# A change to a kernel

A Trainium2 kernel in raw Bass. Each change is traced through the code before it is run; then its result is given, and at the end why.

## The inputs

From the reference program:

~~~python
D_MODEL = 1024
BATCH = 1
SEQ = 1024
DEPTH = 2
DEC_BATCH = 8
DEC_SEQ = 8
PAST_LEN = 8192
PAGE_SIZE = 128
N_MIXERS = 2
N_POOL_LAYERS = (DEPTH + 1) // 2
N_GLA_LAYERS = DEPTH // 2
EXPAND = 2
D_INNER = EXPAND * D_MODEL
POOL_WINDOWS = (2, 4, 8, 16)
N_POOL_GROUPS = len(POOL_WINDOWS)
POOL_GROUP = D_INNER // N_POOL_GROUPS
POOL_BUF = max(POOL_WINDOWS) - 1
GLA_HEADS = 4
GLA_DK = D_MODEL // 2
GLA_DV = D_INNER
GLA_HK = GLA_DK // GLA_HEADS
GLA_HV = GLA_DV // GLA_HEADS
GLA_RANK = 16
GLA_GATE_NORM = 16.0
GLA_CHUNK = 32
GLA_IN = 2 * GLA_DK + 2 * GLA_DV + GLA_RANK
EPS = 1e-6
F32 = jnp.float32
kernel_name = 'hybrid_pool_gla_adaln_step'
_drawn_inputs = setup_inputs
def setup_inputs(seed: int = 0) -> dict:
    key = jax.random.key(seed)
    ks = jax.random.split(key, 20)
    nrm = lambda k, s, sc: jax.random.normal(k, s, F32) * sc
    return {
        'x_prompt': nrm(ks[0], (BATCH, SEQ, D_MODEL), 1.0),
        'x_sample': nrm(ks[1], (DEC_BATCH, DEC_SEQ, D_MODEL), 1.0),
        'c_prompt': nrm(ks[2], (BATCH, D_MODEL), 1.0),
        'c_sample': nrm(ks[3], (DEC_BATCH, D_MODEL), 1.0),
        'state_pool': nrm(ks[4], (N_POOL_LAYERS, DEC_BATCH, POOL_BUF, D_INNER), 1.0),
        'state_gla': nrm(ks[5], (N_GLA_LAYERS, DEC_BATCH, GLA_HEADS, GLA_HK, GLA_HV), 1.0),
        'ada_w': nrm(ks[6], (DEPTH, D_MODEL, 3 * D_MODEL), 0.5 * D_MODEL ** -0.5),
        'ada_b': nrm(ks[7], (DEPTH, 3 * D_MODEL), 0.02),
        'norm_g': 1.0 + nrm(ks[8], (DEPTH, D_MODEL), 0.02),
        'pool_w_in': nrm(ks[9], (N_POOL_LAYERS, D_MODEL, 2 * D_INNER), D_MODEL ** -0.5),
        'pool_w_grp': nrm(ks[10], (N_POOL_LAYERS, N_POOL_GROUPS, POOL_GROUP, POOL_GROUP), POOL_GROUP ** -0.5),
        'pool_scale': 1.0 + nrm(ks[11], (N_POOL_LAYERS, D_INNER), 0.02),
        'pool_w_out': nrm(ks[12], (N_POOL_LAYERS, D_INNER, D_MODEL), D_INNER ** -0.5),
        'gla_w_in': nrm(ks[13], (N_GLA_LAYERS, D_MODEL, GLA_IN), D_MODEL ** -0.5),
        'gla_w_gate_up': nrm(ks[14], (N_GLA_LAYERS, GLA_RANK, GLA_DK), GLA_RANK ** -0.5),
        'gla_b_gate': nrm(ks[15], (N_GLA_LAYERS, GLA_DK), 0.1),
        'gla_norm_g': 1.0 + nrm(ks[16], (N_GLA_LAYERS, GLA_DV), 0.02),
        'gla_w_out': nrm(ks[17], (N_GLA_LAYERS, GLA_DV, D_MODEL), GLA_DV ** -0.5),
        'final_g': 1.0 + nrm(ks[18], (D_MODEL,), 0.02),
    }
def setup_inputs(seed=0):
    import zlib
    import numpy as np
    out = dict(_drawn_inputs(seed))
    spreads = {}
    factors = {'pool_scale': 8.0, 'gla_norm_g': 8.0, 'final_g': 2.896}
    for name, (base, spread) in spreads.items():
        noise = np.random.default_rng([zlib.crc32(name.encode()), seed]).standard_normal(out[name].shape)
        drawn = base * np.exp(spread * noise) if base else spread * noise
        out[name] = __import__('jax').numpy.asarray(drawn.astype(out[name].dtype))
    for name, factor in factors.items():
        out[name] = (out[name] * factor).astype(out[name].dtype)
    return out
~~~

## The kernel

This version passes the check below. Parts that the changes do not touch are left out, as marked.

~~~python
import concourse.bass as bass
from concourse import mybir
from contextlib import ExitStack
P = 128
D = 1024
DI = 2048
KD = D // P
NG = 4
GW = DI // NG
KG = GW // P
TP = 1024
NB = 8
TS = 8
NS = NB * TS
T = TP + NS
BUF = 15
SEG = BUF + TS
WE = BUF + TP + NB * SEG
# ... lines 19 to 26 left out
NT = [(0, 364), (364, 362), (726, 362)]
# ... lines 28 to 38 left out
MINIS = 11
# ... lines 40 to 42 left out
        self.unit, self.slot, self.names, self.after = {}, {}, [], []
        self.set, self.place, self.in_set = [], [], [0, 0]
# ... lines 45 to 55 left out
def trunk(nc, x_prompt, x_sample, c_prompt, c_sample, state_pool, state_gla, ada_w, ada_b, norm_g,
# ... lines 57 to 62 left out
    PP, GP = Plan(POOL_PLAN), Plan(GLA_PLAN)
    ctx = ExitStack()
    with ctx:
# ... lines 66 to 80 left out
        oT = sb("oT", [P, KG, T])
# ... lines 82 to 85 left out
        PQ = sb("PQ", [P, 2560])
        SZ = sb("SZ", [P, T])
# ... lines 88 to 104 left out
        S = sb("S", [P, GW])
# ... lines 106 to 142 left out
        ada0_gate = sb("ada0_gate", [P, 2, KD, 512], stack=start)
        start.close()
        a_hi = sb("a_hi", [P, KG, T], f32r)
        a_lo = sb("a_lo", [P, KG, T], f32r)
# ... lines 147 to 150 left out
        s1 = PQ[:, 0:WE]
        s2 = PQ[:, 1300:1300 + WE]
        vT = [PQ[:, 0:T], PQ[:, T:2 * T]]
        szT = [PQ[:, 0:T], PQ[:, T:2 * T], SZ[:], PQ[:, 0:T]]
        scaled = [SZ[:], PQ[:, T:2 * T]]
# ... lines 156 to 160 left out
        hto = [G[:, 0:TP], oT[:].rearrange("p k t -> p (k t)")[:, 3 * D:3 * D + TP]]
# ... lines 162 to 165 left out
        xrow = [G[:, 0:D], PQ[:, 0:D], PQ[:, 1300:1300 + D], SZ[:, 0:D],
                ada_stage[:].rearrange("p k n -> p (k n)")] + \
               [oT[:, i, 0:D] for i in range(KG)]
        x_order = (0, 1, 2, 3, 5, 6, 7, 8, 4)
        rstd = SZ
        vec_rows = ada_stage[0:NVEC, 0, :]
        c_rows = stage[0:NC_, 1, :]
        mod_rows = oT[:].rearrange("p k t -> p (k t)")[:, 0:3 * D]
        glT = PQ[:, 2 * T:2 * T + NT[0][1]]
# ... lines 175 to 181 left out
        def sem(name):
            return ctx.enter_context(nc.semaphore(name))
        c_loaded, vec_loaded, consts_ready = sem("c_loaded"), sem("vec_loaded"), sem("consts_ready")
        x_loaded = [sem(f"x_loaded{i}") for i in range(NSUP + 1)]
        ada0_loaded = [[sem(f"ada0_loaded{i}_{half}") for half in range(2)] for i in range(6)]
# ... lines 187 to 200 left out
        chain_v, chain_a, chain_p = sem("chain_v"), sem("chain_a"), sem("chain_p")
        yT_done, y_root, y_inverse, y_evac = sem("yT_done"), sem("y_root"), sem("y_inverse"), sem("y_evac")
        y_sums, g_rows_loaded, y_stored = sem("y_sums"), sem("g_rows_loaded"), sem("y_stored")
        class Stream:
            def __init__(self, tag):
                self.w_loaded = [sem(f"{tag}_w_loaded{i}") for i in range(2)]
                self.hi_done = sem(f"{tag}_hi_done")
                self.lo_done = sem(f"{tag}_lo_done")
                self.unit_done = sem(f"{tag}_unit_done")
                self.evac = [sem(f"{tag}_evac{i}") for i in range(2)]
                self.act_ready = sem(f"{tag}_gated")
        L0, L1 = Stream("pool"), Stream("gla")
# ... lines 213 to 218 stand in the diff
        wup_loaded, sp_ready, lg_ready = sem("wup_loaded"), sem("sp_ready"), sem("lg_ready")
        dec_ready = sem("dec_ready")
        kp_zero, kp_exp, kp_ready = sem("kp_zero"), sem("kp_exp"), sem("kp_ready")
        qd_arg, qd_exp, qd_ready = sem("qd_arg"), sem("qd_exp"), sem("qd_ready")
        qs_exp, qs_ready, ks_exp, ks_ready = sem("qs_exp"), sem("qs_ready"), sem("ks_exp"), sem("ks_ready")
# ... lines 224 to 246 left out
        def split_slot(lay, plan, eng, g, j):
            before = plan.after[j - 2] if j >= 2 else plan.after[j - 2] - plan.units
            eng.wait_ge(lay.unit_done, units(plan, g, before))
            eng.wait_ge(lay.w_loaded[j % 2], 16 * (plan.slots // 2) * g + 16 * (j // 2 + 1))
            nc.scalar.activation(w_hi[:, j % 2, :], stage[:, j % 2, :], ACT.Copy).then_inc(lay.hi_done, 1)
        def lo_slots(lay, plan, eng, g, j):
            eng.wait_ge(lay.hi_done, g * plan.slots + j + 1)
            nc.gpsimd.tensor_tensor(w_lo[:, j % 2, :], stage[:, j % 2, :], w_hi[:, j % 2, :].bitcast(f32),
                                    ALU.subtract).then_inc(lay.lo_done, 1)
        def slot_free(lay, plan, g, j, eng):
            wait_apart(eng, lay.lo_done, g * plan.slots + j + 1)
# ... lines 258 to 261 left out
        def rstd_out(act, r):
            for t, (n0, w) in enumerate(NT):
                act.wait_ge(x_rows_done, 3 * r + t + 1)
                nc.scalar.activation(rstd[:, n0:n0 + w], ps[1][:, t, 0:w], ACT.Copy).then_inc(x_rstd, 1)
        def squares_first(act):
            for i, s in enumerate(x_order):
# ... lines 268 to 279 left out
        def squares_between(act):
            for m in range(KD - 1):
# ... lines 282 to 285 left out
                if m == KD - 3:
                    act.wait_ge(L0.unit_done, 3 + NG * PP.units - 2)
                    split_slot(L1, GP, act, 0, 0)
        def squares_last(act):
            act.wait_ge(acc_done, KD - 3)
            for t, (n0, w) in enumerate(NT):
# ... lines 292 to 314 left out
        def rstd_diag(dve, r, diag):
# ... lines 316 to 320 left out
            for s0, s1 in diag_parts:
                nc.vector.tensor_tensor(diag[:, s0 * P:s1 * P].rearrange("p (s t) -> p s t", s=s1 - s0),
                                        ident[:].unsqueeze(1).broadcast_to([P, s1 - s0, P]),
                                        x_cols[:, s0:s1].unsqueeze(2).broadcast_to([P, s1 - s0, P]),
                                        ALU.mult).then_inc(x_diag, 1)
            nc.vector.tensor_scalar(diag[0:NS, TP:T], ident[0:NS, 0:NS], x_cols[0:NS, NSUP:NSUP + 1], None,
                                    ALU.mult).then_inc(x_diag, 1)
# ... lines 328 to 333 left out
        def h_vector(dve, r, mod, before):
            def low(k):
                dve.wait_ge(hhi_ready, KD * r + k + 1)
                nc.vector.scalar_tensor_tensor(
                    out=h_lo[:, k, 0:TP], in0=ht[(k // 2) % 2], scalar=mod[:, k, 0:1],
                    in1=h_hi[:, k, 0:TP].bitcast(f32), op0=ALU.add, op1=ALU.subtract).then_inc(h_ready, 1)
            def scaled_x(k):
# ... lines 341 to 350 left out
                else:
                    nc.vector.scalar_tensor_tensor(out=dst, in0=xT[:, k, 0:TP], scalar=mod[:, 8 + k, 0:1],
                                                   in1=rstd[:, 0:TP], op0=ALU.mult, op1=ALU.mult).then_inc(ht_ready, 1)
            def samples(n):
# ... lines 355 to 362 left out
                nc.vector.tensor_tensor(h4, x_s, r_s, ALU.mult).then_inc(hs_ready, 1)
                dve.wait_ge(hs_ready, done + 1)
                nc.vector.tensor_tensor(h4, h4, a_s, ALU.mult).then_inc(hs_ready, 1)
                dve.wait_ge(hs_ready, done + 2)
                nc.vector.tensor_tensor(h4, h4, sh_s, ALU.add).then_inc(hs_ready, 1)
            def samples_low(n):
                k0, k1 = hs_parts[n]
                dve.wait_ge(hshi_ready, 2 * r + n + 1)
                nc.vector.tensor_tensor(h_lo[:, k0:k1, TP:T], hs[:, k0:k1, :], h_hi[:, k0:k1, TP:T].bitcast(f32),
                                        ALU.subtract).then_inc(hs_low_ready, 1)
            for k in range(0, KD, 2):
                if k in before:
                    before[k]()
# ... lines 376 to 381 left out
        def h_pool(pool, r, k0, k1):
            for k in range(k0 + 1, k1, 2):
                pool.wait_ge(hfull_ready, 4 * r + k // 2 + 1)
                nc.gpsimd.tensor_tensor(h_lo[:, k, 0:TP], hto[(k // 2) % 2], h_hi[:, k, 0:TP].bitcast(f32),
                                        ALU.subtract).then_inc(h_odd_ready, 1)
        def h_scalar(act, r, mod, before):
            for k in range(KD):
                if k in before:
                    before[k]()
# ... lines 391 to 400 left out
        def h_piece(pe, lay, plan, r, name, ks, ahead=None):
            u = plan.unit[name]
            if ks[0] == 0:
                set_ready(pe, lay, plan, 0, u)
                slot_ready(pe, lay, plan, 0, name)
            for k in ks:
# ... lines 407 to 409 left out
                last = product_step(plan.slot[name] % 2, plan.set[u], k, KD, w8, h_hi, h_lo, (0, 1))
            for k in ks:
                pe.wait_ge(hs_low_ready, 2 * r + k // 4 + 1)
                last = product_step(plan.slot[name] % 2, plan.set[u], k, KD, w8, h_hi, h_lo, (2,))
            if ks[-1] == KD - 1:
                last.then_inc(lay.unit_done, 1)
        def mod_finish(dve, r, mod, k0, k1):
            g_b = vecT[:, V_NG + 8 * r + k0:V_NG + 8 * r + k1].unsqueeze(2).broadcast_to([P, k1 - k0, NC_])
            nc.vector.scalar_tensor_tensor(out=mod[:, 8 + k0:8 + k1, :], in0=mod[:, 8 + k0:8 + k1, :], scalar=1.0,
                                           in1=g_b, op0=ALU.add, op1=ALU.mult).then_inc(mod_ready, 1)
        def product_step(p, u, k, kt, weight, act_hi, act_lo, parts=(0, 1, 2)):
            for pas, (w, a) in enumerate(((w_hi, act_hi), (w_hi, act_lo), (w_lo, act_hi))):
                for t in parts:
                    n0, width = NT[t]
                    last = nc.tensor.matmul(ps[u][:, t, 0:width], weight(w[:, p, :], k), a[:, k, n0:n0 + width],
                                            start=(k == 0 and pas == 0), stop=(k == kt - 1 and pas == 2))
            return last
        def product(pe, p, u, kt, weight, act_hi, act_lo, before_k=None):
            for k in range(kt):
                if before_k:
                    before_k(k)
                last = product_step(p, u, k, kt, weight, act_hi, act_lo)
            return last
        def w8(w, k):
            return w[:, k * P:(k + 1) * P]
        def w4(half):
            return lambda w, k: w[:, k * 256 + half * P:k * 256 + half * P + P]
        def slot_ready(pe, lay, plan, g, name):
            pe.wait_ge(lay.lo_done, g * plan.slots + plan.slot[name] + 3)
        def set_ready(pe, lay, plan, g, u):
            pe.wait_ge(lay.evac[plan.set[u]], g * plan.in_set[plan.set[u]] + plan.place[u] + 1)
        def project(pe, lay, plan, g, name, within={}):
            u = plan.unit[name]
            set_ready(pe, lay, plan, g, u)
# ... lines 444 to 456 stand in the diff
                m = int(name[1]) + half
                u = plan.unit[name] + half
                src = ps[plan.set[u]]
                dve.wait_ge(lay.unit_done, units(plan, g, u + 1))
                nc.vector.tensor_tensor(gs_tmp[:].rearrange("p (b t) -> p b t", b=NB),
                                        src[:, 2, N2P:N2P + NS].rearrange("p (b t) -> p b t", b=NB),
                                        mod[:, 16 + m, 1:NC_].unsqueeze(2).broadcast_to([P, NB, TS]),
                                        ALU.mult).then_inc(chain_v, 1)
                chain[0] += 1
                for t, n0, _, w in token_parts():
                    last = nc.vector.scalar_tensor_tensor(
                        out=xT[:, m, n0:n0 + w], in0=src[:, t, 0:w], scalar=mod[:, 16 + m, 0:1],
                        in1=xT[:, m, n0:n0 + w], op0=ALU.mult, op1=ALU.add)
                    if last_group and m == KD - 1 and t < 2:
                        last.then_inc(x_part, 1)
                last.then_inc(lay.evac[plan.set[u]], 1)
                dve.wait_ge(chain_v, chain[0])
                nc.vector.tensor_tensor(xT[:, m, TP:T], xT[:, m, TP:T], gs_tmp[:], ALU.add).then_inc(chain_v, 1)
                chain[0] += 1
# ... lines 476 to 481 stand in the diff
            nc.vector.tensor_tensor(oT[:, i, :], oT[:, i, :], SZ[:], ALU.mult).then_inc(chain_v, 1)
            chain[0] += 1
            dve.wait_ge(chain_v, chain[0])
            nc.vector.tensor_copy(a_hi[:, i, :], oT[:, i, :]).then_inc(chain_v, 1)
            chain[0] += 1
            dve.wait_ge(chain_v, chain[0])
            nc.vector.tensor_tensor(a_lo[:, i, :], oT[:, i, :], a_hi[:, i, :].bitcast(f32),
                                    ALU.subtract).then_inc(lay.act_ready, 1)
            dve.wait_ge(lay.act_ready, g * KG + i + 1)
        def add_head(dve, g, name, chain):
            for half in range(2):
                m = int(name[1]) + half
                u = GP.unit[name] + half
                src, row = ps[GP.set[u]], scaled[half]
                dve.wait_ge(L1.unit_done, units(GP, g, u + 1))
                nc.vector.tensor_tensor(row[:, TP:T].rearrange("p (b t) -> p b t", b=NB),
                                        src[:, 2, N2P:N2P + NS].rearrange("p (b t) -> p b t", b=NB),
                                        mods[1][:, 16 + m, 1:NC_].unsqueeze(2).broadcast_to([P, NB, TS]),
                                        ALU.mult).then_inc(chain_v, 1)
                chain[0] += 1
                for t, n0, _, w in token_parts():
                    last = nc.vector.scalar_tensor_tensor(
                        out=row[:, n0:n0 + w], in0=src[:, t, 0:w], scalar=mods[1][:, 16 + m, 0:1],
                        in1=rms_row[:, n0:n0 + w], op0=ALU.mult, op1=ALU.mult)
                dve.wait_ge(chain_v, chain[0])
                nc.vector.tensor_tensor(row[:, TP:T], row[:, TP:T], rms_row[:, TP:T], ALU.mult).then_inc(chain_v, 1)
                chain[0] += 1
                dve.wait_ge(chain_v, chain[0])
                nc.vector.tensor_tensor(xT[:, m, :], xT[:, m, :], row, ALU.add).then_inc(L1.evac[GP.set[u]], 1)
                dve.wait_ge(L1.evac[GP.set[u]], evacs(GP, g, u))
        def silu_out(act, lay, plan, g, i):
            u = plan.unit[f"Z{i}"]
            act.wait_ge(lay.unit_done, units(plan, g, u + 1))
            if i:
# ... lines 516 to 522 stand in the diff
        w_out1 = gla_w_out[0].rearrange("(q p) n -> p q n", p=P)
        w_grp = pool_w_grp[0].rearrange("g (k p) n -> p (g k) n", p=P)
        ada_v = [ada_w[i].rearrange("(k p) n -> p k n", p=P) for i in range(2)]
        hist_v = state_pool[0].rearrange("b r n -> (b r) n")
        def hist_cols(i):
            return ps[PP.set[PP.unit[f"U{i}"]]][:, 1, HIST:HIST + NB * BUF]
        block = ctx.enter_context(nc.Block())
        @block.sync
        def _(sp):
# ... lines 532 to 537 left out
            def load_ada0(i, q):
                dst = ada0[i] if i < 4 else ada0_gate[:, i - 4, :, :]
                for half in range(2):
                    k = slice(4 * half, 4 * half + 4)
                    sp.dma_start(dst[:, k, :], ada_v[0][:, k, q * 512:(q + 1) * 512])\
                        .then_inc(ada0_loaded[i][half], 16)
            def load_first(i):
                sp.dma_start(stage[:, i, :].rearrange("p (k n) -> p k n", k=KD), w_in0[:, :, i * P:(i + 1) * P])\
                    .then_inc(L0.w_loaded[i], 16)
# ... lines 547 to 556 left out
            def pool_loads(g, first):
                def load(j):
                    slot_free(L0, PP, g, j, sp)
# ... lines 560 to 565 left out
                    else:
                        src = (w_grp if name[0] == "G" else w_out0)[:, ds(g * KG, KG), i * P:(i + 2) * P]
                        dst = dst.rearrange("p (k n) -> p k n", k=KG)
                    sp.dma_start(dst, src).then_inc(L0.w_loaded[j % 2], 16)
                def load_ada(a, minis):
                    wait_apart(sp, mini_done, g * MINIS + minis + 1)
                    sp.dma_start(ada_stage[:], ada_v[1][:, :, ds(g * 6 * P + a * P, P)]).then_inc(ada_loaded, 16)
                def load_hist(i):
                    wait_apart(sp, hist_T, g * KG + i + 1)
                    sp.dma_start(hist[:, i % 2, :], hist_v[:, ds(g * GW + i * P, P)]).then_inc(hist_loaded[i % 2], 16)
                load_ada(0, 0)
                if not first:
                    load_hist(0)
                    load_hist(1)
                for j in range(2 if first else 0, PP.slots):
# ... lines 581 to 590 left out
            sp.wait_ge(mini_free, 1 + MINIS * NG)
# ... lines 592 to 594 left out
            for i in range(4):
                sp.sem_inc(s0_stored[i], 16)
            sp.sem_inc(S_stored, 16)
# ... lines 598 to 646 left out
            sp.wait_ge(L1.act_ready, KG * NG)
# ... lines 648 to 659 left out
        def _(pool):
# ... lines 661 to 705 left out
            pool.sem_inc(L0.lo_done, 2)
# ... lines 707 to 711 left out
            with pool.Fori(1, NG) as g:
                for j in range(PP.slots):
                    lo_slots(L0, PP, pool, g, j)
            pool.wait_ge(L0.lo_done, 2 + NG * PP.slots)
            pool.sem_inc(L1.lo_done, 2)
            pool.wait_ge(wgl_hi, 1)
            pool.tensor_tensor(w_gl_hl[:, :, RANK:2 * RANK], w_gl[:], w_gl_hl[:, :, 0:RANK].bitcast(f32),
                               ALU.subtract).then_inc(wgl_lo, 1)
# ... lines 720 to 723 left out
            def head(g, first):
                for j in range(2 if first else 0, GP.slot["Z1"] + 1):
                    lo_slots(L1, GP, pool, g, j)
                wait_apart(pool, L1.unit_done, units(GP, g, GP.unit["V0"] + 1))
                pool.memset(Kp[:], 0.0).then_inc(kp_zero, 1)
                def scale_kp(s):
                    pool.wait_ge(kp_exp, g * NSUP + s + 1)
                    for b in range(4):
                        last = pool.tensor_tensor(Kp[:, b, 0:CH * (b + 1)], Kp[:, b, 0:CH * (b + 1)],
                                                  kT[:, s * SUP:s * SUP + CH * (b + 1)], ALU.mult)
# ... lines 734 to 743 left out
                for s in range(NSUP + 1):
                    if s + 2 < NSUP:
                        scale_kp(s + 2)
                    if s == 1:
                        lo_slots(L1, GP, pool, g, GP.slot["Z2"])
                    if s == 5:
                        lo_slots(L1, GP, pool, g, GP.slot["Z3"])
                    if s == NSUP:
                        lo_slots(L1, GP, pool, g, GP.slot["O01"])
                    square_sum(s)
                for j in range(GP.slot["O23"], GP.slots):
# ... lines 755 to 760 left out
        def _(act):
# ... lines 762 to 775 left out
            def rows_out(i):
                act.wait_ge(mod_rows_done, i + 1)
                nc.scalar.activation(mod_rows[:, i * 512:(i + 1) * 512], X[i % 2], ACT.Copy)\
                    .then_inc(mod_rows_out, 1)
            def upper_rows():
                rows_out(2)
                rows_out(3)
                act.wait_ge(mod_ready, 2)
            rows_out(0)
            split_slot(L0, PP, act, 0, 0)
            rows_out(1)
            split_slot(L0, PP, act, 0, 1)
# ... lines 788 to 794 stand in the diff
            def pool_group(g, first):
                def u_out(i):
                    u = PP.unit[f"U{i}"]
                    act.wait_ge(L0.unit_done, units(PP, g, u + 1))
                    act.wait_ge(pooled, g * KG + i + 1)
                    seg = G[:, SE0:SE0 + NB * SEG].rearrange("p (b r) -> p b r", b=NB)
                    nc.scalar.activation(seg[:, :, 0:BUF], hist_cols(i).rearrange("p (b r) -> p b r", b=NB), ACT.Copy)
                    for t, n0, _, w in token_parts():
# ... lines 803 to 809 stand in the diff
                def ada_row(a, mini):
                    act.wait_ge(mini_done, g * MINIS + mini + 2)
                    if mini >= 6:
                        ada_out(a - 1)
                    nc.scalar.activation(mod_row[:], X[1][:, P:2 * P], ACT.Copy).then_inc(mini_free, 1)
                def ada_out(a):
# ... lines 816 to 818 left out
                def tail_store(i):
                    act.wait_ge(mini_done, g * MINIS + (1 + i) + 2)
# ... lines 821 to 824 left out
                    act.wait_ge(mini_free, g * MINIS + (1 + i) + 2)
# ... lines 826 to 829 left out
                if not first:
                    split_slot(L0, PP, act, g, 0)
                    split_slot(L0, PP, act, g, 1)
                def last_ada():
                    act.wait_ge(mini_done, g * MINIS + MINIS + 1)
                    ada_out(5).then_inc(mini_free, 1)
                extra = {0: lambda: ada_row(0, 0), 1: lambda: tail_store(0), 2: lambda: tail_store(1),
                         3: lambda: tail_store(2), 4: lambda: tail_store(3), 5: lambda: ada_row(1, 5),
                         6: lambda: ada_row(2, 6), 7: lambda: ada_row(3, 7), 8: lambda: ada_row(4, 8),
                         9: lambda: ada_row(5, 9), 10: last_ada}
# ... lines 840 to 845 stand in the diff
                        split_slot(L0, PP, act, g, j + 2)
                    if j in extra:
                        extra[j]()
            pool_group(0, True)
            with act.Fori(1, NG) as g:
                pool_group(g, False)
# ... lines 852 to 856 left out
            act.wait_ge(L0.unit_done, 3 + NG * PP.units)
# ... lines 858 to 863 left out
            def head(g, first):
                def copy_out(name, dst, scale=1.0, wait=None):
                    u = GP.unit[name]
                    act.wait_ge(L1.unit_done, units(GP, g, u + 1))
                    if wait:
                        wait()
                    for t, (n0, w) in enumerate(NT):
                        last = nc.scalar.activation(dst[:, n0:n0 + w], ps[GP.set[u]][:, t, 0:w], ACT.Copy, scale=scale)
                    last.then_inc(L1.evac[GP.set[u]], 1)
                if not first:
# ... lines 874 to 880 left out
                act.wait_ge(L1.unit_done, units(GP, g, u + 1))
                for t, (n0, w) in enumerate(NT):
                    last = nc.scalar.activation(L[:, n0:n0 + w], ps[GP.set[u]][:, t, 0:w], ACT.Identity,
                                                bias=vecT[:, ds(g + V_BG, 1)])
                last.then_inc(L1.evac[GP.set[u]], 1)
                act.wait_ge(L1.evac[GP.set[u]], evacs(GP, g, u))
                nc.scalar.activation(SZ[:], L[:], ACT.Abs).then_inc(chain_a, 1)
                act.wait_ge(chain_a, 1)
                nc.scalar.activation(SZ[:], SZ[:], ACT.Exp, scale=-1.0).then_inc(chain_a, 1)
                act.wait_ge(chain_a, 2)
                nc.scalar.activation(SZ[:], SZ[:], ACT.Ln, bias=1.0).then_inc(sp_ready, 1)
# ... lines 892 to 943 left out
                def gate_in(i):
                    u = GP.unit[f"Z{i}"]
                    act.wait_ge(L1.unit_done, units(GP, g, u + 1))
                    if i == 3:
                        act.wait_ge(gated, g * KG + 1)
                    for t, (n0, w) in enumerate(NT):
                        last = nc.scalar.activation(szT[i][:, n0:n0 + w], ps[GP.set[u]][:, t, 0:w], ACT.Silu)
                    last.then_inc(L1.evac[GP.set[u]], 1)
                def high(i):
                    act.wait_ge(gated, g * KG + i + 1)
                    nc.scalar.activation(a_hi[:, i, :], oT[:, i, :], ACT.Copy).then_inc(gated_hi, 1)
# ... lines 955 to 975 left out
                split_slot(L1, GP, act, g, GP.slot["O01"])
# ... lines 977 to 986 left out
                split_slot(L1, GP, act, g, GP.slot["O23"])
                high(3)
                u = GP.unit["NRM"]
                act.wait_ge(L1.unit_done, units(GP, g, u + 1))
                for t, (n0, w) in enumerate(NT):
                    last = nc.scalar.activation(rms_row[:, n0:n0 + w], ps[GP.set[u]][:, t, 0:w], ACT.Copy)
                last.then_inc(L1.evac[GP.set[u]], 1)
                for j in range(GP.slot["O45"], GP.slots):
# ... lines 995 to 1010 left out
        def _(dve):
            chain = [0]
            def link(ins):
                chain[0] += 1
                ins.then_inc(chain_v, 1)
                dve.wait_ge(chain_v, chain[0])
            def chain_restart():
                dve.wait_ge(chain_v, chain[0])
                dve.sem_clear(chain_v)
                chain[0] = 0
            for i, s in enumerate(x_order):
# ... lines 1022 to 1029 left out
            def mod_part(part, half, m):
                bias = vecT[:, V_ADAB + m:V_ADAB + m + 4].unsqueeze(2).broadcast_to([P, 4, NC_])
                c = half * 4 * NC_
# ... lines 1033 to 1042 left out
            def gates():
                dve.wait_ge(mod_done, 3)
                mod_part(2, 0, 16)
                mod_part(2, 1, 20).then_inc(gate_ready, 1)
                dve.wait_ge(gate_ready, 1)
            dve.wait_ge(hs_low_ready, 2)
            dve.wait_ge(h_odd_ready, 4)
# ... lines 1050 to 1063 stand in the diff
                            out=dst[:, lo:WE], in0=src[:, lo - sh:WE - sh],
# ... lines 1065 to 1071 stand in the diff
                    seg = src[:, SE0:SE0 + NB * SEG].rearrange("p (b r) -> p b r", b=NB)[:, :, BUF:SEG]
                    useg = G[:, SE0:SE0 + NB * SEG].rearrange("p (b r) -> p b r", b=NB)[:, :, BUF:SEG]
                    link(nc.vector.scalar_tensor_tensor(out=diff[:, TP:T].rearrange("p (b t) -> p b t", b=NB), in0=seg,
                                                        scalar=inv, in1=useg, op0=ALU.mult, op1=ALU.subtract))
                    link(nc.vector.tensor_tensor(diff[:, 0:16], src[:, BUF:BUF + 16],
                                                 cnt_inv[:].rearrange("p g t -> p (g t)")[:, ds(g * 16, 16)], ALU.mult))
                    nc.vector.tensor_tensor(diff[:, 0:16], diff[:, 0:16], G[:, BUF:BUF + 16],
                                            ALU.subtract).then_inc(pooled, 1)
                    dve.wait_ge(pooled, g * KG + i + 2)
                    link(nc.vector.tensor_copy(a_hi[:, i, :], diff))
                    nc.vector.tensor_tensor(a_lo[:, i, :], diff, a_hi[:, i, :].bitcast(f32),
                                            ALU.subtract).then_inc(diff_ready, 1)
                    dve.wait_ge(diff_ready, g * KG + i + 1)
                for i in range(KG):
                    if i in before:
                        before[i]()
                    pool_tile(i)
                for m in range(KG):
                    u = PP.unit["G01"] + m
                    dve.wait_ge(L0.unit_done, units(PP, g, u + 1))
                    for t, (n0, w) in enumerate(NT):
                        last = nc.vector.tensor_scalar(oT[:, m, n0:n0 + w], ps[PP.set[u]][:, t, 0:w],
                                                       vecT[:, ds(g * KG + (V_PS + m), 1)], None, ALU.mult)
                    last.then_inc(L0.evac[PP.set[u]], 1)
# ... lines 1096 to 1102 stand in the diff
                    dve.wait_ge(mini_free, 1 + MINIS * NG)
                    mod_finish(dve, 1, mods[1], 0, KD)
                    dve.wait_ge(mod_ready, 3)
                    for m in range(1, KD - 2):
# ... lines 1107 to 1113 stand in the diff
            rstd_diag(dve, 1, sum_diag)
            link(nc.vector.memset(gs_tmp[:], 0.0))
            dve.sem_inc(lg_ready, 1)
            h_vector(dve, 1, mods[1], {})
            for t, (n0, w) in enumerate(NT):
# ... lines 1119 to 1126 left out
            with dve.Fori(0, NG) as g:
                chain[0] = 0
                dve.wait_ge(sp_ready, g + 1)
                link(nc.vector.scalar_tensor_tensor(out=L[:], in0=L[:], scalar=0.0, in1=SZ[:], op0=ALU.min,
                                                    op1=ALU.subtract))
                link(nc.vector.tensor_scalar(L[:], L[:], 1.0 / 16.0, None, ALU.mult))
                for s in range(NSUP):
                    c = slice(s * SUP, (s + 1) * SUP)
                    nc.vector.tensor_tensor_scan(L[:, c], ones[:, 0:SUP], L[:, c], 0.0, ALU.mult, ALU.add)
                for b in range(NB):
                    c = slice(TP + b * TS, TP + (b + 1) * TS)
                    last = nc.vector.tensor_tensor_scan(L[:, c], ones[:, 0:TS], L[:, c], 0.0, ALU.mult, ALU.add)
                last.then_inc(lg_ready, 1)
                def v_rows(i):
                    u = GP.unit[f"VT{i}"]
                    dve.wait_ge(L1.unit_done, units(GP, g, u + 1))
                    for half in range(2):
                        nc.vector.tensor_copy(v[:, 4 * half:4 * half + 4, i * P:(i + 1) * P],
                                              ps[1][:, half, :].rearrange("p (s n) -> p s n", s=4))
                    link(nc.vector.tensor_copy(v_s[:, i * P:(i + 1) * P], ps[1][:, 2, 0:P]))
                    nc.vector.tensor_tensor(v_s[NS:P, i * P:(i + 1) * P], ps[1][NS:P, 2, 0:P],
                                            v_s[NS:P, i * P:(i + 1) * P].bitcast(f32), ALU.subtract)\
                        .then_inc(L1.evac[1], 1)
                def qd_args(s):
# ... lines 1151 to 1154 left out
                    nc.vector.tensor_tensor(qd[:, CH:SUP].rearrange("p (b t) -> p b t", b=3),
                                            L[:, c0 + CH:c0 + SUP].rearrange("p (b t) -> p b t", b=3),
                                            L[:, c0 + CH - 1:c0 + SUP - 1:CH].unsqueeze(2).broadcast_to([P, 3, CH]),
                                            ALU.subtract).then_inc(qd_arg, 1)
                def scale_qk(s):
                    c = slice(s * SUP, (s + 1) * SUP)
                    dve.wait_ge(qd_exp, g * NSUP + s + 1)
                    nc.vector.tensor_tensor(qd[:], qd[:], qT[:, c], ALU.mult).then_inc(qd_ready, 1)
                    dve.wait_ge(ks_exp, g * NSUP + s + 1)
                    nc.vector.tensor_tensor(ks[:], ks[:], kT[:, c], ALU.mult).then_inc(ks_ready, 1)
                def scale_qs(s):
                    dve.wait_ge(qs_exp, g * NSUP + s + 1)
                    nc.vector.tensor_tensor(qs[:], qs[:], qT[:, s * SUP:(s + 1) * SUP], ALU.mult).then_inc(qs_ready, 1)
# ... lines 1168 to 1173 left out
                def state(s):
# ... lines 1175 to 1178 left out
                    else:
                        dve.wait_ge(upd_done, g * NSUP + s + 1)
                        dve.wait_ge(S_ready, g * NSUP + s)
                        nc.vector.scalar_tensor_tensor(out=S[:], in0=S[:], scalar=dec[:, s:s + 1], in1=ps[1][:, 2, :],
                                                       op0=ALU.mult, op1=ALU.add).then_inc(S_ready, 1)
                def ks_rows(b):
                    if b >= 1:
                        dve.wait_ge(smp_upd, g * NB + b)
                    link(nc.vector.tensor_scalar(ksm[:, 0, :], ksT_s[:], seq_rows[:, b:b + 1], None, ALU.mult))
                    nc.vector.scalar_tensor_tensor(out=ksm[:, 1, :], in0=ksT_s[:], scalar=seq_rows[:, b:b + 1],
                                                   in1=ksm[:, 0, :].bitcast(f32), op0=ALU.mult,
                                                   op1=ALU.subtract).then_inc(ksm_ready, 1)
                def sample_state(b):
                    dve.wait_ge(smp_upd, g * NB + b + 1)
                    nc.vector.scalar_tensor_tensor(
                        out=v[:, b, :], in0=v[:, b, :], scalar=dec[:, NSUP + b:NSUP + b + 1], in1=ps[1][:, 2, :],
                        op0=ALU.mult, op1=ALU.add).then_inc(s0_ready, 1)
                def gate_product(i):
                    u = GP.unit[f"Z{i}"]
                    dve.wait_ge(L1.evac[0], evacs(GP, g, u))
                    nc.vector.scalar_tensor_tensor(out=oT[:, i, :], in0=oT[:, i, :],
                                                   scalar=vecT[:, ds(g * KG + (V_GN + i), 1)], in1=szT[i],
                                                   op0=ALU.mult, op1=ALU.mult).then_inc(gated, 1)
                def low(i):
# ... lines 1203 to 1208 left out
                    dve.wait_ge(gated_hi, g * KG + i + 1)
                    nc.vector.tensor_tensor(a_lo[:, i, :], oT[:, i, :], a_hi[:, i, :].bitcast(f32),
                                            ALU.subtract).then_inc(L1.act_ready, 1)
# ... lines 1212 to 1215 left out
                nc.vector.tensor_tensor(ks_s[:].rearrange("p (b t) -> p b t", b=NB), l_end,
                                        L[:, TP:T].rearrange("p (b t) -> p b t", b=NB), ALU.subtract).then_inc(smp_arg, 1)
# ... lines 1218 to 1222 left out
                nc.vector.tensor_tensor(ks_s[:], ks_s[:], kT[:, TP:T], ALU.mult).then_inc(smp_ready, 1)
# ... lines 1224 to 1229 left out
                nc.vector.tensor_tensor(att_lo[:], att_s[:], att_hi[:].bitcast(f32),
                                        ALU.subtract).then_inc(smp_attr, 1)
# ... lines 1232 to 1251 left out
                dve.sem_inc(L1.evac[1], 1)
# ... lines 1253 to 1261 left out
                nc.vector.tensor_scalar(rms_diag[0:NS, TP:T], ident[0:NS, 0:NS], rms_cols[0:NS, NSUP:NSUP + 1], None,
                                        ALU.mult).then_inc(odiag_ready, 1)
# ... lines 1264 to 1270 left out
                dve.wait_ge(L1.evac[GP.set[u]], evacs(GP, g, u))
# ... lines 1272 to 1277 left out
            for s in range(NSUP + 1):
# ... lines 1279 to 1282 left out
                nc.vector.scalar_tensor_tensor(out=y_rows[0:n, s, :], in0=ps_y[s % 3][0:n].rearrange("p a n -> p (a n)"),
                                               scalar=y_rms[0:n, s:s + 1], in1=g_rows[0:n, :], op0=ALU.mult,
                                               op1=ALU.mult).then_inc(y_evac, 1)
        @block.tensor
        def _(pe):
# ... lines 1288 to 1293 left out
            for i, s in enumerate(x_order):
# ... lines 1295 to 1307 left out
            pe.sem_inc(mini_done, 1)
            pe.sem_inc(hist_T, 2)
# ... lines 1310 to 1320 left out
            def mod_project(i):
                if i >= 2:
                    pe.wait_ge(mod_ready, i // 2)
                    pe.wait_ge(mod_rows_out, i - 1)
                src = ada0[i] if i < 4 else ada0_gate[:, i - 4]
                for k in range(KD):
                    if k % 4 == 0:
                        pe.wait_ge(ada0_loaded[i][k // 4], 16)
                    rows = slice(CG * (k % 4), CG * (k % 4) + CG)
                    last = nc.tensor.matmul(X[i % 2][rows, :], csT[:, k * NC_:k * NC_ + CG], src[:, k, :], start=(k < 4),
                                            stop=(k >= 4))
                last.then_inc(mod_rows_done, 1)
            pe.sem_inc(L0.unit_done, 3)
            def start_sets(lay):
                pe.sem_inc(lay.evac[0], 1)
                pe.sem_inc(lay.evac[1], 1)
            start_sets(L0)
            pe.sem_inc(L1.unit_done, 3)
# ... lines 1339 to 1343 left out
            def piece(name, ks):
                h_piece(pe, L0, PP, 0, name, ks, lambda: hist_mini(0, int(name[1])))
            mod_project(0)
            mod_project(1)
            mod_turn(0)
            mod_turn(1).then_inc(mod_done, 1)
            mod_project(2)
# ... lines 1351 to 1353 left out
            mod_project(3)
            piece("U1", (1,))
            mod_turn(2)
            mod_turn(3).then_inc(mod_done, 1)
            piece("U0", (2, 3))
            piece("U1", (2, 3))
            piece("U0", (4, 5))
            mod_project(4)
            piece("U0", (6, 7))
            piece("U1", (4, 5))
            mod_project(5)
            piece("U1", (6, 7))
            mod_turn(4)
            mod_turn(5).then_inc(mod_done, 1)
            def pool_products(g, first):
                def ada_turn():
                    return nc.tensor.matmul(X[1][:, 2 * P:2 * P + NC_], mod_row[:], sel[:], start=True, stop=True)
                def ada_mini(a, mini):
                    wait_apart(pe, mini_free, g * MINIS + mini + 1)
# ... lines 1373 to 1375 left out
                    for k in range(KD):
                        rows = slice(CG * (k % 4), CG * (k % 4) + CG)
                        last = nc.tensor.matmul(X[1][rows, P:2 * P], csT[:, k * NC_:k * NC_ + CG], ada_stage[:, k, :], start=(k < 4),
                                                stop=(k >= 4))
                    last.then_inc(mini_done, 1)
                def tail_mini(i):
                    u = PP.unit[f"U{i}"]
                    wait_apart(pe, L0.evac[PP.set[u]], evacs(PP, g, u))
                    wait_apart(pe, mini_free, g * MINIS + (1 + i) + 1)
                    if i == 0:
                        ada_turn()
                    nc.tensor.transpose(X[1][0:NS + BUF, 0:P], tail[:], ident[:]).then_inc(mini_done, 1)
                if first:
                    ada_mini(0, 0)
                for name in PP.names[2 if first else 0:]:
                    if name[0] == "U":
                        i = int(name[1])
                        within = {0: lambda: hist_mini(g, i)}
                        if first:
                            within[4] = lambda: tail_mini(i - 2)
                        project(pe, L0, PP, g, name, within)
                    elif name[0] == "Z":
# ... lines 1398 to 1403 stand in the diff
                    if j == 0:
                        ada_mini(0, 0)
                    if (3 if first else 1) <= j <= 4:
                        tail_mini(j - 1)
                    if 5 <= j <= 9:
                        ada_mini(j - 4, j)
                    if j == 10:
                        wait_apart(pe, mini_free, g * MINIS + MINIS)
                        ada_turn().then_inc(mini_done, 1)
# ... lines 1413 to 1429 left out
            for t, (n0, width) in enumerate(NT):
                if t == 2:
                    pe.wait_ge(L1.evac[0], evacs(GP, 0, GP.unit["Q"]))
                for k in range(KD):
                    for pas, a in enumerate((h_hi, h_lo)):
                        last = nc.tensor.matmul(gl_out[t][0:2 * RANK, 0:width], w_gl_hl[:, k, :], a[:, k, n0:n0 + width],
# ... lines 1436 to 1438 left out
            def head(g, first):
                def v_transpose(i):
# ... lines 1441 to 1443 left out
                    pe.wait_ge(L1.evac[GP.set[src]], evacs(GP, g, src))
# ... lines 1445 to 1447 left out
                    for half in (slice(0, NS), slice(NS, P)):
                        last = nc.tensor.matmul(ps[GP.set[u]][half, 2, 0:P], vT[i % 2][:, TP:T], ident[:],
                                                start=True, stop=True)
                    last.then_inc(L1.unit_done, 1)
                def log_decay():
# ... lines 1453 to 1455 left out
                    for t, (n0, width) in enumerate(NT):
# ... lines 1457 to 1459 left out
                    last.then_inc(L1.unit_done, 1)
                filled = [0]
                def fill(n):
                    for f in range(filled[0], filled[0] + n):
# ... lines 1464 to 1468 left out
                        last = product_step(GP.slot[name] % 2, GP.set[u], k, KD, w8, h_hi, h_lo)
                        if k == KD - 1:
                            last.then_inc(L1.unit_done, 1)
# ... lines 1472 to 1521 left out
                def sample_inter(b0):
                    for b in (b0, b0 + 1):
                        pe.wait_ge(s0_loaded[b % 4], g * 32 + (b // 4) * 16 + 16)
                        first = b < 4
# ... lines 1526 to 1594 left out
                pe.sem_inc(L1.unit_done, 1)
# ... lines 1596 to 1603 left out
                last.then_inc(L1.unit_done, 1)
# ... lines 1605 to 1610 left out
                last.then_inc(L1.unit_done, 1)
# ... lines 1612 to 1647 left out
~~~

## The check

Each version is built for the chip and then run in the instruction-level simulator with its race detector on. The run must end, and the outputs must be finite and agree with the reference within bounds. A version can fail by a data race, a semaphore race, a deadlock, NaN or inf, wrong values, a read of memory that it has not written, or a refusal by the build. The simulator fills memory that was never written with NaN and refuses most reads of bytes that still belong to an earlier tile. The race detector takes semaphore waits and drains, with what follows from them, as order. Queue order serves between TensorE's matmuls and transposes, except in the row-tile case below; on another engine it does not order a compute instruction's write after an earlier compute instruction's read, whatever the distance. It also counts as data races, when nothing orders them, two engines on one PSUM bank and 32-partition quadrant, reads included; two matmuls from different row tiles of one tiling mode into one bank and quadrant; and two Pool instructions in which different Q7 cores both read or both write the same 16 partitions, the cores being counted from each operand's start partition. A wait on an engine's compute instruction covers its earlier compute instructions. Most reads of SBUF or PSUM bytes last written under another tensor's name are refused, padding included.

## Change 1, to the kernel above

~~~diff
--- before.py
+++ after.py
@@ -213,6 +213,7 @@
         ada_loaded, mini_done, mini_free = sem("ada_loaded"), sem("mini_done"), sem("mini_free")
         hist_loaded, hist_T = [sem("hist_loaded0"), sem("hist_loaded1")], sem("hist_T")
         pooled, diff_ready = sem("pooled"), sem("diff_ready")
+        silu_part, act_part = sem("silu_part"), sem("act_part")
         tail_stored = [sem("tail_stored0"), sem("tail_stored1")]
         wgl_loaded, wgl_hi, wgl_lo, gl_done, gl_ready = (sem("wgl_loaded"), sem("wgl_hi"), sem("wgl_lo"),
                                                           sem("gl_done"), sem("gl_ready"))
@@ -444,13 +445,23 @@
             slot_ready(pe, lay, plan, g, name)
             product(pe, plan.slot[name] % 2, plan.set[u], KD, w8, h_hi, h_lo,
                     before_k=lambda k: k in within and within[k]()).then_inc(lay.unit_done, 1)
-        def project_inner(pe, lay, plan, g, name, ready):
+        def project_inner(pe, lay, plan, g, name, ready, parts=None):
             for half in range(2):
                 u = plan.unit[name] + half
                 set_ready(pe, lay, plan, g, u)
                 if half == 0:
                     slot_ready(pe, lay, plan, g, name)
-                product(pe, plan.slot[name] % 2, plan.set[u], KG, w4(half), a_hi, a_lo,
+                p, c = plan.slot[name] % 2, plan.set[u]
+                if parts and half == 0:
+                    for k in range(KG - 1):
+                        pe.wait_ge(ready, g * KG + k + 1)
+                        product_step(p, c, k, KG, w4(half), a_hi, a_lo)
+                    for t in range(3):
+                        pe.wait_ge(parts, g * 3 + t + 1)
+                        last = product_step(p, c, KG - 1, KG, w4(half), a_hi, a_lo, (t,))
+                    last.then_inc(lay.unit_done, 1)
+                    continue
+                product(pe, p, c, KG, w4(half), a_hi, a_lo,
                         before_k=lambda k: pe.wait_ge(ready, g * KG + k + 1)).then_inc(lay.unit_done, 1)
         def add_branch(dve, lay, plan, g, name, mod, chain, last_group):
             for half in range(2):
@@ -476,6 +487,21 @@
                 dve.wait_ge(chain_v, chain[0])
                 if last_group:
                     dve.sem_inc(x_done, 1)
+        def gate_parts(dve, g, chain):
+            i = KG - 1
+            for t, (n0, w) in enumerate(NT):
+                c = slice(n0, n0 + w)
+                dve.wait_ge(silu_part, g * 3 + t + 1)
+                nc.vector.tensor_tensor(oT[:, i, c], oT[:, i, c], SZ[:, c], ALU.mult).then_inc(chain_v, 1)
+                chain[0] += 1
+                dve.wait_ge(chain_v, chain[0])
+                nc.vector.tensor_copy(a_hi[:, i, c], oT[:, i, c]).then_inc(chain_v, 1)
+                chain[0] += 1
+                dve.wait_ge(chain_v, chain[0])
+                nc.vector.tensor_tensor(a_lo[:, i, c], oT[:, i, c], a_hi[:, i, c].bitcast(f32),
+                                        ALU.subtract).then_inc(act_part, 1)
+            dve.wait_ge(act_part, g * 3 + 3)
+            dve.sem_inc(L0.act_ready, 1)
         def gate_tile(dve, lay, plan, g, i, chain):
             u = plan.unit[f"Z{i}"]
             dve.wait_ge(lay.evac[plan.set[u]], evacs(plan, g, u))
@@ -516,7 +542,13 @@
                 act.wait_ge(lay.act_ready, g * KG + i)
             for t, (n0, w) in enumerate(NT):
                 last = nc.scalar.activation(SZ[:, n0:n0 + w], ps[plan.set[u]][:, t, 0:w], ACT.Silu)
-            last.then_inc(lay.evac[plan.set[u]], 1)
+                if i == KG - 1:
+                    last.then_inc(silu_part, 1)
+            if i == KG - 1:
+                act.wait_ge(silu_part, g * 3 + 3)
+                act.sem_inc(lay.evac[plan.set[u]], 1)
+            else:
+                last.then_inc(lay.evac[plan.set[u]], 1)
         w_in0 = pool_w_in[0].rearrange("(k p) n -> p k n", p=P)
         w_in1 = gla_w_in[0].rearrange("(k p) n -> p k n", p=P)
         w_out0 = pool_w_out[0].rearrange("(q p) n -> p q n", p=P)
@@ -788,7 +820,6 @@
             act.wait_ge(mod_ready, 1)
             h_scalar(act, 0, mods[0], {4: upper_rows})
             rows_out(4)
-            rows_out(5)
             act.sem_inc(mini_free, 1)
             act.sem_inc(tail_stored[0], 32)
             act.sem_inc(tail_stored[1], 32)
@@ -803,7 +834,7 @@
                         nc.scalar.activation(G[:, BUF + n0:BUF + n0 + w], ps[PP.set[u]][:, t, 0:w], ACT.Copy)
                     smp = ps[PP.set[u]][:, 2, N2P:N2P + NS]
                     nc.scalar.activation(seg[:, :, BUF:SEG], smp.rearrange("p (b t) -> p b t", b=NB), ACT.Copy)
-                    act.wait_ge(mini_done, g * MINIS + (1 + i) + 1)
+                    act.wait_ge(mini_done, g * MINIS + (1 + i if i else 0) + 1)
                     nc.scalar.activation(tail[:, 0:NS], smp, ACT.Copy)
                     nc.scalar.activation(tail[:, NS:NS + BUF], ps[PP.set[u]][:, 2, N2P - BUF:N2P], ACT.Copy)\
                         .then_inc(L0.evac[PP.set[u]], 1)
@@ -840,6 +871,8 @@
                 for j, name in enumerate(PP.names):
                     if name[0] == "U":
                         u_out(int(name[1]))
+                    if first and j == 0:
+                        rows_out(5)
                     if name[0] == "Z":
                         silu_out(act, L0, PP, g, int(name[1]))
                     if j + 2 < PP.slots:
@@ -1050,14 +1083,14 @@
             link(nc.vector.memset(G[:, 0:BUF], 0.0))
             chain_restart()
             dve.sem_inc(pooled, 1)
-            def pool_group(g, last_group, before={}):
+            def pool_group(g, last_group, steps=3, before={}):
                 chain[0] = 0
                 def pool_tile(i):
                     u = PP.unit[f"U{i}"]
                     dve.wait_ge(L0.evac[PP.set[u]], evacs(PP, g, u))
                     link(nc.vector.tensor_tensor(s1[:, 1:WE], G[:, 1:WE], G[:, 0:WE - 1], ALU.add))
                     src, dst, have = s1, s2, 1
-                    for k in range(3):
+                    for k in range(steps):
                         sh = 2 << k
                         lo = have + sh
                         link(nc.vector.scalar_tensor_tensor(
@@ -1065,7 +1098,7 @@
                             scalar=win_on[:].rearrange("p g k -> p (g k)")[:, ds(g * 3 + k, 1)],
                             in1=src[:, lo:WE], op0=ALU.mult, op1=ALU.add))
                         src, dst, have = dst, src, lo
-                    diff = s1[:, 0:T]
+                    diff = (s1 if steps % 2 else s2)[:, 0:T]
                     inv = win_inv[:, ds(g, 1)]
                     nc.vector.scalar_tensor_tensor(out=diff[:, 0:TP], in0=src[:, BUF:BUF + TP], scalar=inv,
                                                    in1=G[:, BUF:BUF + TP], op0=ALU.mult, op1=ALU.subtract)
@@ -1096,7 +1129,10 @@
                 for i in range(KG):
                     if i == 0:
                         dve.wait_ge(L0.evac[PP.set[PP.unit["G23"] + 1]], evacs(PP, g, PP.unit["G23"] + 1))
-                    gate_tile(dve, L0, PP, g, i, chain)
+                    if i == KG - 1:
+                        gate_parts(dve, g, chain)
+                    else:
+                        gate_tile(dve, L0, PP, g, i, chain)
                 for name in ("O01", "O23", "O45"):
                     add_branch(dve, L0, PP, g, name, mods[0], chain, last_group)
                 if last_group:
@@ -1107,7 +1143,7 @@
                         add_squares(dve, m)
                 add_branch(dve, L0, PP, g, "O67", mods[0], chain, last_group)
                 chain_restart()
-            pool_group(0, False, {1: gates})
+            pool_group(0, False, 0, {1: gates})
             with dve.Fori(1, NG - 1) as g:
                 pool_group(g, False)
             pool_group(NG - 1, True)
@@ -1398,6 +1434,8 @@
                         project(pe, L0, PP, g, name)
                     elif name[0] == "G":
                         project_inner(pe, L0, PP, g, name, diff_ready)
+                    elif name == "O01":
+                        project_inner(pe, L0, PP, g, name, L0.act_ready, act_part)
                     else:
                         project_inner(pe, L0, PP, g, name, L0.act_ready)
                     j = PP.slot[name]
~~~

### Trace

1. The hunks in order.
 - New semaphores `silu_part` and `act_part`.
 - `project_inner` gains `parts`: for half 0 the last k step is split by token part.
 - `gate_parts` is new: it gates tile 3 of `oT`, `a_hi`, `a_lo` and `SZ` in three parts, then does `dve.sem_inc(L0.act_ready, 1)`.
 - `silu_out` for i = 3 increments `silu_part` per part, waits, then does `sem_inc` on `evac`.
 - `rows_out(5)` leaves the Act prologue (X[1], `mod_rows` in `oT`).
 - The `tail` wait in `u_out` for i = 0 falls from 2 to 1 at g = 0.
 - `rows_out(5)` reappears after `u_out(0)` of the first group.
 - `pool_group` gains `steps`, with `diff` chosen by parity; group 0 uses 0.
 - The DVE loop calls `gate_parts` for i = 3, and PE passes `act_part` for O01.

2. Semaphore counts for the parts, g = 0. Act makes `silu_part` 1, 2, 3; DVE waits `g * 3 + t + 1` = 1, 2, 3. DVE makes `act_part` 1, 2, 3; PE waits the same. At g = 3 the waits are 10, 11, 12 after 9 earlier increments. Each semaphore has one incrementing engine, and the numbers agree.

3. `act_ready`. Tiles 0 to 2 give 1, 2, 3 at g = 0. `gate_parts` waits `act_part` 3, then adds the fourth. Half 1 of O01 and the later O units wait `g * KG + k + 1` up to 4, and the increment exists. Half 0 waits only 1 to 3, then the parts. Every range of `a_hi[:, 3, c]` has a chain wait before the `a_lo` subtract carrying `act_part`, so PE reads both after they are written.

4. Could `SZ` be overwritten early? `silu_out(3)` waits `act_ready` g*4+3, after tile 2 read `SZ`. Z0 of the next group waits for its unit, which PE issues after O01 half 1 waited `act_ready` g*4+4. For `evac`, Act waits `silu_part` g*3+3 before its `sem_inc`, so the set is free only after the reads. Closed.

5. Accumulation in the split step. `product_step(..., (t,))` with k = 3 runs the three passes on bank t, with stop at k = 3, pas = 2. Start was given per bank at k = 0. Each bank holds one chain and gets the same additions.

6. `steps = 0`. `s1[:, 1:WE]` is the window-2 sum; src stays `s1`, and `diff` is `s2[:, 0:T]`, columns 1300 to 2387 of a 2560-wide `PQ`. Reads of src start at `BUF` = 15, so column 0 is not needed. With three steps src ends in `s2` and `diff` is `s1`, as before. POOL_WINDOWS[0] is 2, so group 0 needs no further doubling. Every `link` waits on `chain_v`, and the pair between is on disjoint columns. Values hold.

7. The `tail` wait. After mini m of group g, `mini_done` is g*11 + m + 2. The new wait g*11 + 1 is the last mini of the previous group, which follows transpose 3 of `tail`. For g = 0 it is the start value from `pe.sem_inc(mini_done, 1)`. `tail` is not overwritten under a reader.

8. Does the move of `rows_out(5)` deadlock? `u_out(0)` needs U0, finished by `piece("U0", (6, 7))` ahead of `mod_project(5)`, and `pooled` 1, which DVE gives before group 0. Neither needs `rows_out(5)`. The old wait of 2 would have needed `ada_mini(0, 0)`, which PE issues after `mod_turn(5)`; that is why it was lowered. DVE meets `gates` (`mod_done` 3) only before tile 1. No cycle.

9. X[1]. `act.sem_inc(mini_free, 1)` now precedes `rows_out(5)`, while `ada_mini(0, 0)` writes X[1] columns 128 to 255. PE issues it after `mod_turn(5)`, which turns the rows that `rows_out(5)` writes. The body of `mod_turn` is left out; it needs those rows, so a wait on them is the plausible order.

10. What else rested on the old place of `rows_out(5)`? It begins with `act.wait_ge(mod_rows_done, i + 1)`, that is 6, which covers the matmuls of `mod_project(5)`. Formerly every `u_out(0)` instruction followed it, hence so did the `evac` increment that DVE waits on in `pool_tile(0)`. `u_out(0)` also waited `mini_done` 2 before that increment, later still on PE. Both orders are gone for tile 0.

11. What does `mod_project(5)` read that DVE writes in tile 0? `src = ada0_gate[:, i - 4]`, so half 1 of `ada0_gate`. That tensor was taken from the `start` stack, then `start.close()`, then `a_hi` and `a_lo` are allocated. `ada0_gate` is 2*8*512*4 = 32768 bytes per partition; `a_hi` and `a_lo` are 4*1088*4 = 17408 bytes each, 34816 together. If they start where `ada0_gate` started, `a_hi[:, 0, :]` is bytes 0 to 4351, in half 0, and `a_lo[:, 0, :]` is bytes 17408 to 21759. Half 1 begins at 16384, so `a_lo` tile 0 covers bytes 1024 to 5375 of it: the weights of k = 0, 1 and 2 of `mod_project(5)`. Other tensors on `start` are in left-out lines and could shift this.

12. Is the write ordered by another route? Tile 0 waits `evac` of U0, then chain and `pooled` values of its own engine. `evac` now follows: `rows_out(4)` (`mod_rows_done` 5, covering `mod_project(4)` and half 0), U0's `unit_done`, `pooled`, and `mini_done` 1. On PE the order is `mod_project(4)`, U0 (6, 7), U1 (4, 5), `mod_project(5)`. None of these waits covers `mod_project(5)`. The earlier DVE waits `hs_low_ready` and `h_odd_ready` concern the h tiles. `gates` waits `mod_done` 3 but runs ahead of tile 1. So the write of `a_lo[:, 0, :]` and the PE read of `ada0_gate[:, 1]` have no order.

13. Correction to the scope of step 10: tile 1 onward is ordered by `gates`, so only tile 0 is exposed. With `steps` = 0, tile 0 also reaches its `a_lo` write three doublings sooner. The Trainium skill's architecture page says engines run in parallel and synchronize only through semaphores; nothing else separates these two.

14. `mod_rows` in `oT` columns 2560 to 3071 is written later than before. DVE first writes these columns of `oT` after G01, which needs `diff_ready` of tile 1, after `gates`. Ordered.

15. The gating in parts, the counts and the window shortcut hold. The forecast is a data race between DVE's first `a_lo` tile and the gate weights still being read by PE. It is visible to a detector on any schedule, with the exact overlap depending on unseen `start` allocations.

Verdict before the run: it fails with a data race (chance of passing: 22 in 100).

### Result

The version failed with a data race.

~~~text
RaceCondition: Single-core race (core 0)
WRITE(a_lo) without proper synchronization with prior op READ(ada0_gate) which is PE instruction #269, but this WRITE is only synchronized with PE instructions through #250.
Prior Instruction I-4369 :  PE Matmult wait:S[ada0_loaded5_0]>=16 out=[dt.float32@psX_set+512:[[1024, 32], [1, 512]]] in=[dt.float32@ada0_gate_set+4096:[[8192, 128], [1, 512]], dt.float32@csT_set:[[95, 128], [1, 32]]] start_tensor_calc=True stop_tensor_calc=False tile_size=(128, 32) tile_position=(0, 0) 
Current Instruction I-2701 : DVE TensorTensor wait:S[chain_v]>=4 out=[dt.float32r@a_lo_set:[[4352, 128], [1, 1088]]] in=[dt.float32@PQ_set+1300:[[2560, 128], [1, 1088]], dt.float32@a_hi_set:[[4352, 128], [1, 1088]]] op=AluOpType.subtract  update:S[diff_ready]++1
  Fi
~~~

## Trying a fix

Steps 11 and 12 found it: `WRITE(a_lo)` is I-2701, DVE's first tile; `READ(ada0_gate)` is PE #269, the k = 0 matmul of `mod_project(5)`, beyond the covered #250. DVE needs `mod_rows_done` 6, placed after the sums so that tile 0 still starts early.

~~~diff
--- before.py
+++ after.py
@@ -1112,4 +1112,6 @@
                                             ALU.subtract).then_inc(pooled, 1)
                     dve.wait_ge(pooled, g * KG + i + 2)
+                    if steps == 0 and i == 0:
+                        dve.wait_ge(mod_rows_done, 6)
                     link(nc.vector.tensor_copy(a_hi[:, i, :], diff))
                     nc.vector.tensor_tensor(a_lo[:, i, :], diff, a_hi[:, i, :].bitcast(f32),
~~~

`mod_project(5)` makes the sixth `mod_rows_done` increment on its last matmul, so the wait covers all its reads of `ada0_gate`, and both `a_hi` and `a_lo` of tile 0 come after it. PE reaches that point from `mod_ready` 2 and `rows_out(3)`, both ahead of tile 0, so no cycle appears. The remaining risk is a second order lost with `rows_out(5)`, in left-out lines such as `mod_turn`, or a fault in the gating parts. Chance of passing: 82 in 100.

The patched version passed the check.

The run confirms that a wait for `mod_rows_done` 6 closes the race, and that the moved `rows_out(5)` can stay; the patched version was not run on a chip. The patch cures the fault. Only tile 0 of group 0 waits; its `a_hi` copy is held too, whose overlap with half 1 no message showed. The wait could stand one line lower, just before the `a_lo` subtract, which is untested.

## Why change 1 failed

The deciding rule, in the Trainium skill's architecture page, is that engines synchronize only through semaphores. Memory reused after `start.close()` brings no order of its own.

Before the change, two waits that `u_out(0)` inherited or made protected the write: `mod_rows_done` 6 in `rows_out(5)`, and `mini_done` 2. The change moved the one and lowered the other.

A chip could be harmed: that matmul also waits for a DMA, so it may run after the write and read overwritten gate weights; a DMA that itself lands after the write would overwrite `a_lo` instead.

The trace in hindsight. Steps 10 to 12 decided it, and they hold: they find the two lost waits, the reuse of `ada0_gate` and the PE order that leaves `mod_project(5)` uncovered.

Step 11 made its offsets conditional on `a_hi` starting where `ada0_gate` did, with the other `start` tensors left out. The message confirms an overlap with k = 0; the reach into k = 1 and 2 stays unproved.

Step 9 guessed at the unprinted `mod_turn`. The patched version still has `act.sem_inc(mini_free, 1)` ahead of `rows_out(5)`, and its pass agrees with that guess, though the lines remain unseen. It also keeps the gating in parts, `steps` = 0 and the lowered `tail` wait, which supports steps 2 to 8.

To carry over. When a wait is lowered, or a wait or an evacuation is moved later on one engine, list every access that relied on it through later increments, above all first writes into memory reused from a closed allocation whose old tensor another engine still reads.
